# A change to a kernel

A Trainium2 kernel in raw Bass. Each change is traced through the code before it is run; then its result is given, and at the end why.

## The inputs

From the reference program:

~~~python
D_MODEL = 2048
BATCH = 1
SEQ = 256
DEPTH = 2
EPS = 1e-6
NEG = -1e30
F32 = jnp.float32
A_HEADS = 8
A_HEAD_DIM = 128
A_BLOCK = 256
A_TOPK = 3
A_QCHUNK = 64
T5_BUCKETS = 32
T5_MAX_DIST = 128
B_HEADS = 4
B_QK_DIM = 128
B_V_DIM = 256
B_CONV = 4
B_CHUNK = 64
C_HEADS = 8
C_Q_RANK = 512
C_KV_RANK = 256
C_NOPE = 128
C_ROPE = 64
C_V_DIM = 128
C_QBLOCK = 128
ROPE_THETA = 10000.0
A_W = A_HEADS * A_HEAD_DIM
B_QK_W = B_HEADS * B_QK_DIM
B_V_W = B_HEADS * B_V_DIM
C_W = C_HEADS * C_V_DIM
BRANCH_WIDTH = 1024
N_BRANCH = 3
SPLIT_SIZES = (A_W, A_W, A_W, A_W,
               B_QK_W, B_QK_W, B_V_W, B_HEADS, B_HEADS,
               B_V_W, B_V_W,
               C_Q_RANK, C_KV_RANK, C_ROPE, C_W,
               N_BRANCH * D_MODEL)
D_IN = int(sum(SPLIT_SIZES))
SPLIT_POINTS = tuple(int(v) for v in np.cumsum(SPLIT_SIZES)[:-1])
kernel_name = 'hybrid_moba_mlstm_mla_block'
_drawn_inputs = setup_inputs
def setup_inputs(seed: int = 0) -> dict:
    key = jax.random.key(seed)
    ks = jax.random.split(key, 17)
    nrm = jax.random.normal
    return {
        'x': nrm(ks[0], (BATCH, SEQ, D_MODEL), F32),
        'norm_gain': 1.0 + 0.02 * nrm(ks[1], (DEPTH, D_MODEL), F32),
        'w_in': nrm(ks[2], (DEPTH, D_MODEL, D_IN), F32) * D_MODEL ** -0.5,
        't5_table': 0.5 * nrm(ks[3], (T5_BUCKETS, A_HEADS), F32),
        'mlstm_conv_w': nrm(ks[4], (DEPTH, B_CONV, 2 * B_QK_W), F32) * B_CONV ** -0.5,
        'mlstm_conv_b': 0.01 * nrm(ks[5], (DEPTH, 2 * B_QK_W), F32),
        'mlstm_i_bias': 0.1 * nrm(ks[6], (DEPTH, B_HEADS), F32),
        'mlstm_f_bias': jnp.linspace(3.0, 6.0, B_HEADS, dtype=F32)[None, :] + 0.1 * nrm(ks[7], (DEPTH, B_HEADS), F32),
        'mlstm_out_norm': 1.0 + 0.02 * nrm(ks[8], (DEPTH, B_V_W), F32),
        'mla_q_norm': 1.0 + 0.02 * nrm(ks[9], (DEPTH, C_Q_RANK), F32),
        'mla_kv_norm': 1.0 + 0.02 * nrm(ks[10], (DEPTH, C_KV_RANK), F32),
        'mla_w_uq': nrm(ks[11], (DEPTH, C_Q_RANK, C_HEADS * (C_NOPE + C_ROPE)), F32) * C_Q_RANK ** -0.5,
        'mla_w_ukv': nrm(ks[12], (DEPTH, C_KV_RANK, C_HEADS * (C_NOPE + C_V_DIM)), F32) * C_KV_RANK ** -0.5,
        'w_branch': nrm(ks[13], (DEPTH, N_BRANCH, BRANCH_WIDTH, D_MODEL), F32) * BRANCH_WIDTH ** -0.5,
        'w_out': nrm(ks[14], (DEPTH, D_MODEL, D_MODEL), F32) * D_MODEL ** -0.5,
        'final_norm': 1.0 + 0.02 * nrm(ks[15], (D_MODEL,), F32),
    }
def setup_inputs(seed=0):
    import zlib
    import numpy as np
    out = dict(_drawn_inputs(seed))
    spreads = {}
    factors = {'norm_gain': 4.736,
     'mlstm_conv_b': 39.9,
     'mlstm_i_bias': 200.0,
     'mlstm_out_norm': 8.0,
     'mla_q_norm': 8.0,
     'mla_kv_norm': 8.0,
     'final_norm': 20.748}
    for name, (base, spread) in spreads.items():
        noise = np.random.default_rng([zlib.crc32(name.encode()), seed]).standard_normal(out[name].shape)
        drawn = base * np.exp(spread * noise) if base else spread * noise
        out[name] = __import__('jax').numpy.asarray(drawn.astype(out[name].dtype))
    for name, factor in factors.items():
        out[name] = (out[name] * factor).astype(out[name].dtype)
    return out
~~~

## The kernel

This version passes the check below. Parts that the changes do not touch are left out, as marked.

~~~python
import numpy as np
import concourse.bass as bass
from concourse import mybir
F32, F32R = mybir.dt.float32, mybir.dt.float32r
ALU, ACT, AX = mybir.AluOpType, mybir.ActivationFunctionType, mybir.AxisListType
P = 128
L = 2
S = 256
D = 2048
DT = D // P
EPS = 1e-6
NEG = -1e30
RING = 4
AHEAD = 3
C_A, C_B, C_H, C_U, C_C, C_G, C_M, C_O = 0, 24, 48, 80, 108, 172, 268, 316
CHUNKS = 348
G_A, G_B, G_H, G_U, G_C, G_G, G_M, G_O = 0, 3, 6, 10, 20, 28, 44, 52
WIDTHS = [3] + [4] * 11 + [3] * 4 + [4] * 40
BEFORE = [sum(WIDTHS[:g]) for g in range(len(WIDTHS) + 1)]
EARLY = [BEFORE[g] - g for g in range(len(WIDTHS) + 1)]
STRIPS, EARLIES = BEFORE[-1], EARLY[-1]
TOTAL = L * CHUNKS + RING
FREE = 1
PC_G, PC_N, PC_Q, PC_KV, PC_Y, PC_M = 0, 8, 16, 17, 18, 24
PIECES = 28
EARLY_PIECES = 6
Q_NG, Q_CONV, Q_ON, Q_QN, Q_KVN, Q_IB, Q_FB, NPAR = 0, 16, 56, 64, 68, 70, 71, 72
A_SCALE = 128 ** -0.5
C_SCALE = 192 ** -0.5
B_SCALE = 128 ** -0.5 / 4
LOG1P = [1 / 15, 1 / 13, 1 / 11, 1 / 9, 1 / 7, 1 / 5, 1 / 3]
def build(nc, w, xin, consts, params, table, onehot, out):
    bias_scratch = nc.dram_tensor("bias_scratch", (8, P * 384), F32).ap()
    x_saved_dram = nc.dram_tensor("x_saved_dram", (P, DT * S), F32).ap()
    base = 16512
    offset = [base]
    def at(name, shape, dtype, where):
        return nc.alloc_sbuf_tensor_at(name, [P, *shape] if isinstance(shape, tuple) else shape, dtype, offset=where)
    def new(name, shape, dtype=F32):
        size = 4 * int(np.prod(shape))
        t = at(name, shape, dtype, offset[0])
        offset[0] += (size + 31) // 32 * 32
        return t
    def region(size):
        where = offset[0]
        offset[0] += size
        return where
    act = new("act", (DT, 512), F32R)
    raw = new("raw", (RING, 2, 512))
    w_hi = new("w_hi", (RING, 2, 512), F32R)
    w_lo = new("w_lo", (RING, 2, 512), F32R)
# ... lines 52 to 56 left out
    bias_wide = at("bias_wide", (8, 384), F32, r1 + 4096)
# ... lines 58 to 61 left out
    merged = at("merged", (DT, S), F32, r2 + 16384)
    x_sq = at("x_sq", (DT, S), F32, r2 + 16384)
    c_sq = at("c_sq", (6, S), F32, r2 + 16384)
    g_diag = at("g_diag", (4, S), F32, r2 + 16384 + 8192)
# ... lines 66 to 68 left out
    gi = [at(f"gi{n}", (S,), F32, r3 + 1024 * n) for n in range(12)]
    qk_conv = at("qk_conv", (2, S), F32, r3)
    qk_tanh = at("qk_tanh", (2, S), F32, r3 + 2048)
    qk = at("qk", (2, S), F32, r3 + 4096)
# ... lines 73 to 89 left out
    t_log = at("t_log", (384,), F32, tp)
# ... lines 91 to 99 left out
    const = new("const", (1024,))
# ... lines 101 to 107 left out
    stats = new("stats", (2, 6))
# ... lines 109 to 112 left out
    mask, cos, sin = const[:, 256:512], const[:, 512:768], const[:, 768:1024]
    row_max, den, den_inv = small[:, 0:2], small[:, 8:10], small[:, 16:18]
    acc = nc.alloc_psum_tensor("acc", [P, 4, 512], F32)
    ps_s = nc.alloc_psum_tensor("ps_s", [P, 512], F32)
    ps_t = nc.alloc_psum_tensor("ps_t", [P, 512], F32)
    ps_o = nc.alloc_psum_tensor("ps_o", [P, 512], F32)
    ps_g = nc.alloc_psum_tensor("ps_g", [P, 512], F32)
    sem = nc.alloc_semaphore
    consts_in, params_in, table_in, x_in = sem("consts_in"), sem("params_in"), sem("table_in"), sem("x_in")
    raw_in = [sem(f"raw_in{r}") for r in range(RING)]
    hi_ready, split_ready, chunk_used = sem("hi_ready"), sem("split_ready"), sem("chunk_used")
    strip_done, carry_ready, acc_free = sem("strip_done"), sem("carry_ready"), sem("acc_free")
    piece_src, piece_hi, piece_lo = sem("piece_src"), sem("piece_hi"), sem("piece_lo")
    ones_ready, table_ready, bias_mm, bias_sb = sem("ones_ready"), sem("table_ready"), sem("bias_mm"), sem("bias_sb")
    bias_out, bias_ready = sem("bias_out"), sem("bias_ready")
    x_squared, sq_ready, x_normed, sums_ready, var_ready, std_ready, rstd_ready = (
        sem("x_squared"), sem("sq_ready"), sem("x_normed"), sem("sums_ready"), sem("var_ready"), sem("std_ready"),
# ... lines 130 to 132 left out
    th_ready, prod_ready, merged_done = sem("th_ready"), sem("prod_ready"), sem("merged_done")
    f_abs, f_exp, m_sum, m_exp, g_ready, g_cols = (
        sem("f_abs"), sem("f_exp"), sem("m_sum"), sem("m_exp"), sem("g_ready"), sem("g_cols"))
    b_tap, b_conv, b_tanh, b_vs, b_g, b_log, b_exp, b_s, b_vt_mm, b_sc, b_den, b_pt, b_ptc, b_pv, b_hn, b_out, b_kept = (
        sem(f"b_{n}") for n in ("tap", "conv", "tanh", "vs", "g", "log", "exp", "s", "vt_mm", "sc", "den", "pt", "ptc",
                                "pv", "hn", "out", "kept"))
    c_squares, l_sums, l_var, l_std, n_in, n_t, n_out = (
        sem(n) for n in ("c_squares", "l_sums", "l_var", "l_std", "n_in", "n_t", "n_out"))
# ... lines 141 to 144 left out
    stored, final_ready = sem("stored"), sem("final_ready")
    def normed(s):
        return (ev, th)[s // 4 % 2][:, s % 4]
    def gain_of(l):
        return lambda s: par_all[:, bass.ds(l * NPAR + s, 1)]
    def own_gain(s):
        return par[:, Q_NG + s:Q_NG + s + 1]
    block_cm = nc.Block()
    block = block_cm.__enter__()
    @block.sync
    def _(sp):
        sp.dma_start(onehot_sb[0:33, :], onehot).then_inc(table_in, 16)
        sp.dma_start(table_sb[0:32, :], table).then_inc(table_in, 16)
        sp.dma_start(par_all[:], params).then_inc(params_in, 16)
        sp.dma_start(raw[:, 0], w[0]).then_inc(raw_in[0], 16)
        sp.dma_start(x[:], xin).then_inc(x_in, 16)
        for r in range(1, RING):
            sp.dma_start(raw[:, r], w[r]).then_inc(raw_in[r], 16)
        sp.dma_start(const[:], consts).then_inc(consts_in, 16)
        sp.wait_ge(x_in, 16)
        sp.dma_start(x_saved_dram, x[:].rearrange("p t s -> p (t s)")).then_inc(x_saved, 16)
        with sp.Fori(1, TOTAL // RING) as turn:
            for r in range(RING):
                sp.wait_ge(split_ready, RING * turn + (r - RING + 1))
                sp.dma_start(raw[:, r], w[RING * turn + r]).then_inc(raw_in[r], 16)
        for r in range(RING):
            sp.wait_ge(raw_in[r], 16 * (TOTAL // RING))
        sp.wait_ge(final_ready, 4)
        sp.dma_start(out, merged[:]).then_inc(stored, 16)
        sp.wait_ge(x_saved, 16 * (L + 1))
        sp.wait_ge(stored, 16)
    @block.tensor
    def _(pe):
        mm = nc.tensor.matmul
        def chunk(c, free, j, operand, k0, begin, end, strips=4):
            slot = j % RING
            pe.wait_ge(split_ready, c + (j + 1))
            for s in range(strips):
                if begin:
                    pe.wait_ge(acc_free, free(s))
                for kk in range(2):
                    mm(acc[:, s, :], w_hi[:, slot, kk, s * P:(s + 1) * P], operand[:, k0 + kk, :],
                       start=begin and kk == 0, stop=False)
                    last = mm(acc[:, s, 0:S], w_lo[:, slot, kk, s * P:(s + 1) * P], operand[:, k0 + kk, 0:S],
                              start=False, stop=end and kk == 1)
                if end and s < strips - 1:
                    last.then_inc(strip_done, 1)
            last.then_inc(chunk_used, 1)
        def after_four(e, group=0):
            return lambda s: e + (4 * group + s + 1)
        def after_layer_group(e0, group):
            def free(s):
                g = max((g for g in range(group) if WIDTHS[g] > s), default=None)
                return e0 + ((s - 4 if g is None else BEFORE[g] + s) + 5)
            return free
        def causal_scores(q, k):
            n = len(q)
            for cols, qs, ks in ((slice(0, 256), slice(128, 256), slice(0, 256)),
                                 (slice(256, 384), slice(0, 128), slice(0, 128))):
                for t in range(n):
                    last = mm(ps_s[:, cols], q[t][:, qs], k[t][:, ks], start=t == 0, stop=t == n - 1)
            return last
        def transpose_probs():
            nc.tensor.transpose(ps_t[:, 0:128], probs[:, 256:384], ident)
            nc.tensor.transpose(ps_t[:, 128:256], probs[:, 0:128], ident)
            return nc.tensor.transpose(ps_t[:, 256:384], probs[:, 128:256], ident)
        def head_scores(q, k, v):
            causal_scores(q, k)
            nc.tensor.transpose(ps_g[:, 0:128], v[:, 0:128], ident)
            nc.tensor.transpose(ps_g[:, 128:256], v[:, 128:256], ident).then_inc(h_scores, 1)
        def head_transposes(count):
            pe.wait_ge(h_probs, count)
            transpose_probs().then_inc(h_pt, 1)
        def head_values(count):
            pe.wait_ge(h_ptc, count)
            mm(ps_o[:, 0:256], v_t[:, 0:128], probs_t[:, 0:256], start=True, stop=False)
            mm(ps_o[:, 128:256], v_t[:, 128:256], probs_t[:, 256:384], start=False, stop=True).then_inc(h_pv, 1)
        def sum_squares(count):
            pe.wait_ge(sq_ready, count)
            mm(ps_g[:, 0:S], ones[:], sq_sum[:, 0], start=True, stop=False)
            mm(ps_g[:, 0:S], ones[:], sq_sum[:, 1], start=False, stop=True).then_inc(sums_ready, 1)
        pe.wait_ge(table_ready, 1)
        for h in range(8):
            bank = acc[:, h, 0:384] if h < 4 else (ps_s, ps_t, ps_o, ps_g)[h - 4][:, 0:384]
            last = mm(bank, table_bc[0:33, h, :], onehot_sb[0:33, :], start=True, stop=True)
            if h < 2:
                last.then_inc((chunk_used, b_pv)[h], FREE)
        last.then_inc(bias_mm, 1)
        pe.wait_ge(bias_sb, 1)
        pe.wait_ge(consts_in, 16)
        with pe.Fori(0, L) as l:
            pieces = pe.snap(l * PIECES + FREE)
            c = pe.snap(l * CHUNKS + C_A)
            e0 = pe.snap(l * STRIPS)
            for j in range(24):
                pe.wait_ge(piece_lo, pieces + ((PC_G if j < 8 else PC_N) + j % 8 + 1) if j < 16 else pieces + PC_Q)
                chunk(c, after_layer_group(e0, j // 8), j, act, 2 * (j % 8), j % 8 == 0, j % 8 == 7,
                      strips=WIDTHS[j // 8])
                if j == 0:
                    sum_squares(l + 1)
            with pe.Fori(0, 3) as i:
                c = pe.snap(l * CHUNKS + C_B + i * 8)
                e = pe.snap(l * STRIPS + BEFORE[G_B] + 4 * i)
                for j in range(8):
                    chunk(c, after_four(e), j, act, 2 * j, j == 0, j == 7)
            pe.wait_ge(g_ready, l + 1)
            for n, rows in enumerate((gi[8], gi[10])):
                for t in range(2):
# ... lines 253 to 332 left out
            def gate_and_branch(c, e, j):
                if j < 8:
                    chunk(c, after_four(e), j, act, 2 * j, j == 0, j == 7)
                else:
                    chunk(c, after_four(e, 1), j, y_act, 2 * (j - 8), j == 8, j == 11)
# ... lines 338 to 369 left out
    def _(a):
        def split_ahead(c, j):
            m = j + AHEAD
            a.wait_ge(raw_in[m % RING], 4 * c + (16 * (m // RING) + 16))
            a.wait_ge(chunk_used, c + j + FREE)
            nc.scalar.activation(w_hi[:, m % RING], raw[:, m % RING], ACT.Copy).then_inc(hi_ready, 1)
        def empty(c, early, j, strips=4):
            for s in range(strips):
                if s < strips - 1:
                    a.wait_ge(strip_done, early + (s + 1))
                else:
                    a.wait_ge(chunk_used, c + (j + 1) + FREE)
                nc.scalar.copy(carry[:, s], acc[:, s, S:2 * S]).then_inc(carry_ready, 1)
        def gate_tanh(e):
            a.wait_ge(acc_free, e + 8)
            nc.scalar.activation(th[:], ev[:], ACT.Tanh, scale=0.5).then_inc(th_ready, 1)
        def piece(dst, src, scale=1.0):
            nc.scalar.activation(dst, src, ACT.Copy, scale=scale).then_inc(piece_hi, 1)
        def head_vt(count, z=None):
            a.wait_ge(h_scores, count)
            if z is not None:
                nc.scalar.activation(z_tanh[:], z, ACT.Tanh, scale=0.5)
            nc.scalar.copy(v_t[:], ps_g[:, 0:S])
        def exps(bias0, bias1, scale, done, sums):
            kw = ({}, {}) if not sums else (dict(accum_out=den[:, 1:2]), dict(accum_out=den[:, 0:1]))
            nc.scalar.activation(probs[:, 0:256], t_log[:, 0:256], ACT.Exp, bias=bias1, scale=scale, **kw[0])
            nc.scalar.activation(probs[:, 256:384], t_log[:, 256:384], ACT.Exp, bias=bias0, scale=scale,
                                 **kw[1]).then_inc(done, 1)
        def head_exp(count):
            a.wait_ge(h_max, count)
            exps(row_max[:, 0:1], row_max[:, 1:2], 1.0, h_exp, True)
        def head_pt(count):
            a.wait_ge(h_pt, count)
            nc.scalar.copy(probs_t[:], ps_t[:, 0:384]).then_inc(h_ptc, 1)
        def gained(k, gain, source):
            for s in range(2 * k, 2 * k + 2):
                last = nc.scalar.activation(act[:, s, 0:S], source(s), ACT.Copy, scale=gain(s))
            last.then_inc(piece_hi, 1)
        a.wait_ge(x_in, 16)
        nc.scalar.activation(x_sq[:], x[:], ACT.Square).then_inc(x_squared, 1)
        for n in range(AHEAD):
            a.wait_ge(raw_in[n], 16)
            nc.scalar.activation(w_hi[:, n], raw[:, n], ACT.Copy).then_inc(hi_ready, 1)
        a.wait_ge(params_in, 16)
        for k in range(EARLY_PIECES):
            gained(k, gain_of(0), lambda s: x[:, s])
        with a.Fori(0, L) as l:
            c = a.snap(l * CHUNKS + C_A)
            early = a.snap(l * EARLIES)
            for j in range(24):
                split_ahead(c, j)
                if j < 8 - EARLY_PIECES:
                    gained(j + EARLY_PIECES, gain_of(l), lambda s: x[:, s])
                if j == 1:
                    a.wait_ge(var_ready, l + 1)
                    nc.scalar.activation(rstd[:], rstd[:], ACT.Sqrt).then_inc(std_ready, 1)
                if j % 8 == 7:
                    empty(c, early + EARLY[j // 8], j, strips=WIDTHS[j // 8])
                if j == 4:
                    a.wait_ge(par_ready, l + 1)
                if 4 <= j < 12:
                    k = j - 4
                    a.wait_ge(x_normed, l * 8 + (k + 1))
                    a.wait_ge(chunk_used, c + (k + 1) + FREE)
                    gained(k, own_gain, normed)
                if j == 15:
                    a.wait_ge(f_abs, l + 1)
                    nc.scalar.activation(gi[2][0:4], gi[2][0:4], ACT.Exp, scale=-1.0).then_inc(f_exp, 1)
                if j == 21:
                    a.wait_ge(m_sum, l + 1)
                    nc.scalar.activation(gi[10][0:4], gi[9][0:4], ACT.Exp, scale=-1.0).then_inc(m_exp, 1)
            with a.Fori(0, 3) as i:
                c = a.snap(l * CHUNKS + C_B + i * 8)
                for j in range(8):
                    split_ahead(c, j)
                empty(c, l * EARLIES + EARLY[G_B] + 3 * i, 7)
            with a.Fori(0, 4) as i:
                c = a.snap(l * CHUNKS + C_H + i * 8)
                n = a.snap(l * 4 + i)
                cp = a.snap(i * 10 + Q_CONV)
                for j in range(8):
                    split_ahead(c, j)
                    if j == 0:
                        a.wait_ge(acc_free, l * STRIPS + (BEFORE[G_H] + 4))
                        for s in range(2):
                            last = nc.scalar.activation(
                                qk_conv[:, s], first[:, bass.ds(7 + 4 * s + i, 1), :], ACT.Identity,
                                scale=par[:, bass.ds(cp + (5 * s + 3), 1)], bias=par[:, bass.ds(cp + (5 * s + 4), 1)])
                        last.then_inc(b_tap, 1)
                    if j == 1:
                        a.wait_ge(b_conv, n + 1)
                        nc.scalar.activation(qk_tanh[:], qk_conv[:], ACT.Tanh, scale=0.5).then_inc(b_tanh, 1)
                    if j == 2:
                        a.wait_ge(b_log, n + 1)
                        exps(b_cols[:, 0, bass.ds(i, 1)], b_cols[:, 1, bass.ds(i, 1)], 1.0, b_exp, False)
                    if j == 5:
                        a.wait_ge(b_vt_mm, n + 1)
                        nc.scalar.copy(b_vt[:], ps_g[:].rearrange("p (t s) -> p t s", t=2))
                    if j == 6:
                        a.wait_ge(b_pt, n + 1)
                        nc.scalar.copy(probs_t[:], ps_t[:, 0:384]).then_inc(b_ptc, 1)
                    if j == 7:
                        a.wait_ge(b_den, n + 1)
# ... lines 473 to 570 left out
            def output(i, preparing):
                c = a.snap(l * CHUNKS + C_O + i * 8)
                for j in range(8):
                    split_ahead(c, j)
                    if preparing and 2 <= j < 2 + EARLY_PIECES:
                        gained(j - 2, gain_of(l + 1), lambda s: x[:, s])
                empty(c, l * EARLIES + EARLY[G_O] + 3 * i, 7)
                a.wait_ge(x_added, l * 4 + i + 1)
                nc.scalar.activation(sq_new[:], x[:, bass.ds(4 * i, 4), :], ACT.Square).then_inc(x_squared, 1)
# ... lines 580 to 586 left out
    def _(v):
        V = nc.vector
        def split_ahead(c, j):
            m = (j + AHEAD) % RING
            v.wait_ge(hi_ready, c + (j + AHEAD + 1))
            V.tensor_tensor(w_lo[:, m], raw[:, m], w_hi[:, m].bitcast(F32), ALU.subtract).then_inc(split_ready, 1)
        def empty(e, dst, strips=4, free=None):
            v.drain()
            if free is not None:
                v.wait_ge(*free)
            for s in range(strips):
                v.wait_ge(carry_ready, e + (s + 1))
                V.tensor_tensor(dst(s), acc[:, s:s + 1, 0:S], carry[:, s:s + 1], ALU.add).then_inc(acc_free, 1)
        def piece(count, dst, src, hi, scale=None):
            v.wait_ge(piece_hi, count)
            if scale is None:
                V.tensor_tensor(dst, src, hi.bitcast(F32), ALU.subtract).then_inc(piece_lo, 1)
            else:
                V.scalar_tensor_tensor(dst, src, scale, hi.bitcast(F32), ALU.mult, ALU.subtract).then_inc(piece_lo, 1)
        def logits(scale, bias1, bias0, count):
            v.wait_ge(h_scores, count)
            V.scalar_tensor_tensor(t_log[:, 0:256], ps_s[:, 0:256], scale, bias1, ALU.mult, ALU.add)
            V.scalar_tensor_tensor(t_log[:, 256:384], ps_s[:, 256:384], scale, bias0, ALU.mult, ALU.add)
            v.drain()
            V.tensor_reduce(row_max[:, 1:2], t_log[:, 0:256], AX.X, ALU.max, negate=True)
            V.tensor_reduce(row_max[:, 0:1], t_log[:, 256:384], AX.X, ALU.max, negate=True).then_inc(h_max, 1)
        def norm_probs(count, z, tanh):
            v.wait_ge(h_exp, count)
            V.reciprocal(den_inv, den)
            if z is not None:
                V.scalar_tensor_tensor(z_gate[:], tanh, 1.0, z, ALU.add, ALU.mult)
            v.drain()
            V.tensor_scalar(probs[:, 0:256], probs[:, 0:256], den_inv[:, 1:2], 0.5, ALU.mult, ALU.mult)
            V.tensor_scalar(probs[:, 256:384], probs[:, 256:384], den_inv[:, 0:1], 0.5, ALU.mult,
                            ALU.mult).then_inc(h_probs, 1)
        def norm_stats(count):
            v.wait_ge(sums_ready, count)
            V.tensor_scalar(rstd[:], ps_g[:, 0:S], 1.0 / D, EPS, ALU.mult, ALU.add).then_inc(var_ready, 1)
            v.wait_ge(std_ready, count)
            V.reciprocal(rstd[:], rstd[:])
            v.drain()
        V.memset(ones[:], 1.0).then_inc(h_out, FREE)
        V.memset(table_bc[32:33], NEG).then_inc(piece_lo, FREE)
        v.wait_ge(table_in, 32)
        V.tensor_copy(table_bc[0:32], table_sb[0:32].rearrange("p (h o) -> p h o", o=1).to_broadcast([32, 8, P])
                      ).then_inc(table_ready, 1)
        v.wait_ge(bias_mm, 1)
        V.tensor_copy(bias_wide[:, 0:4], acc[:, :, 0:384])
        for n, bank in enumerate((ps_s, ps_t, ps_o, ps_g)):
            last = V.tensor_copy(bias_wide[:, 4 + n], bank[:, 0:384])
        last.then_inc(bias_sb, 1)
        for _ in range(4):
            v.drain()
            V.memset(stats[:], 0.0).then_inc(acc_free, 1)
        def gained_low(k, gain, source, count):
            v.wait_ge(piece_hi, count)
            for s in range(2 * k, 2 * k + 2):
                last = V.scalar_tensor_tensor(act[:, s, S:2 * S], source(s), gain(s),
                                              act[:, s, 0:S].bitcast(F32), ALU.mult, ALU.subtract)
            last.then_inc(piece_lo, 1)
        v.wait_ge(x_squared, 1)
        V.tensor_reduce(sq_sum[:, 0], x_sq[:].rearrange("p t s -> p s t"), AX.X, ALU.add)
        V.memset(sq_sum[:, 1], 0.0).then_inc(sq_ready, 1)
        for n in range(AHEAD):
            v.wait_ge(hi_ready, n + 1)
            V.tensor_tensor(w_lo[:, n], raw[:, n], w_hi[:, n].bitcast(F32), ALU.subtract).then_inc(split_ready, 1)
        for k in range(EARLY_PIECES):
            gained_low(k, gain_of(0), lambda s: x[:, s], k + 1)
        with v.Fori(0, L) as l:
            pieces = v.snap(l * PIECES)
            e0 = v.snap(l * STRIPS)
            c = v.snap(l * CHUNKS + C_A)
            f_in, i_in, e_f, u_f, r_f, z_f, z2, ser, neg_m, m_b, _, one4 = (t[0:4, :] for t in gi)
            for j in range(24):
                if j % 8 == 7:
                    empty(e0 + BEFORE[j // 8], lambda s: first[:, BEFORE[j // 8] + s:BEFORE[j // 8] + s + 1],
# ... lines 663 to 668 left out
                if j < 8 - EARLY_PIECES:
                    k = j + EARLY_PIECES
                    gained_low(k, gain_of(l), lambda s: x[:, s], pieces + (k + 1))
                if j == 1:
                    v.wait_ge(sums_ready, l + 1)
                    V.tensor_scalar(rstd[:], ps_g[:, 0:S], 1.0 / D, EPS, ALU.mult, ALU.add).then_inc(var_ready, 1)
                if j == 2:
                    v.wait_ge(std_ready, l + 1)
                    V.reciprocal(rstd[:], rstd[:]).then_inc(rstd_ready, 1)
                    v.wait_ge(par_ready, l + 1)
                if 4 <= j < 12:
                    gained_low(j - 4, own_gain, normed, pieces + (8 + j - 4 + 1))
                if j == 14:
                    v.drain()
                    V.tensor_scalar(f_in, first[96:100, 0], par[96:100, Q_FB:Q_FB + 1], None, ALU.add)
                    V.tensor_scalar(i_in, first[64:68, 0], par[64:68, Q_IB:Q_IB + 1], None, ALU.add)
                    V.memset(one4, 1.0)
                    v.drain()
                    V.scalar_tensor_tensor(e_f, f_in, -1.0, f_in, ALU.mult, ALU.max).then_inc(f_abs, 1)
                if j == 16:
                    v.wait_ge(f_exp, l + 1)
# ... lines 690 to 714 left out
                if j == 20:
# ... lines 716 to 718 left out
                    V.tensor_tensor_scan(z_f, e_f, e_f, 0.0, ALU.max, ALU.max)
                    v.drain()
                    V.tensor_tensor(m_b, z_f, z2, ALU.add).then_inc(m_sum, 1)
                if j == 21:
                    v.drain()
                    V.tensor_scalar(neg_m, z_f, -1.0, None, ALU.mult)
                    V.tensor_tensor(g_diag[0:4], e_f.rearrange("p (o s) -> p o s", o=1).to_broadcast([4, 4, S]),
                                    const[0:4, 0:4].rearrange("p (h o) -> p h o", o=1).to_broadcast([4, 4, S]), ALU.mult)
                    v.wait_ge(m_exp, l + 1)
                    V.memset(stats[:], 0.0).then_inc(g_ready, 1)
            with v.Fori(0, 3) as i:
                c = v.snap(l * CHUNKS + C_B + i * 8)
                for j in range(8):
# ... lines 732 to 736 left out
            with v.Fori(0, 4) as i:
# ... lines 738 to 740 left out
                for j in range(8):
                    if j == 7:
                        empty(l * STRIPS + BEFORE[G_H] + 4 * i, lambda s: ev[:, s:s + 1], free=(gated, l * 6 + i + FREE))
                    split_ahead(c, j)
                    if j == 0:
                        v.wait_ge(b_tap, n + 1)
                        for back in range(1, 4):
# ... lines 748 to 754 left out
                        last.then_inc(b_conv, 1)
                    if j == 2:
                        v.wait_ge(b_tanh, n + 1)
                        V.scalar_tensor_tensor(qk[:], qk_tanh[:], 1.0, qk_conv[:], ALU.add, ALU.mult)
                        v.wait_ge(b_g, n + 1)
                        V.tensor_tensor(t_log[:, 0:256], ps_g[:, 0:256], mask, ALU.add)
                        V.tensor_tensor(t_log[:, 256:384], ps_g[:, 0:128], mask[:, 128:256], ALU.add).then_inc(b_log, 1)
                    if j == 4:
                        v.wait_ge(b_exp, n + 1)
                        v.wait_ge(b_s, n + 1)
# ... lines 765 to 784 left out
            def normed_head(b):
                for t in range(2):
                    last = V.tensor_scalar(b_norm[:, t], hb[:, b, t], b_mv[:, b, t, 0:1],
                                           b_var[:, 2 * b + t:2 * b + t + 1], ALU.subtract, ALU.mult)
                last.then_inc(n_in, 1)
# ... lines 790 to 844 left out
            with v.Fori(0, 4) as i:
# ... lines 846 to 849 left out
                for j in range(16):
# ... lines 851 to 860 left out
                    for u in range(2):
# ... lines 862 to 866 left out
                        if j == s + 5:
                            v.wait_ge(h_pv, h + (u + 1))
                            y = y_bc[:, 1, bass.ds(2 * i + u, 1), :]
                            V.tensor_tensor(y, ps_o[:, 0:S].rearrange("p (o s) -> p o s", o=1), y, ALU.mult).then_inc(h_out, 1)
            V.memset(merged[:], 0.0)
            def gate_and_branch(e, turn, j):
                if j == 7:
                    empty(e, lambda s: ev[:, s:s + 1], free=(merged_done, turn + FREE))
                if j == 11:
                    empty(e + 4, lambda s: ev[:, s:s + 1], free=(th_ready, turn + l * 6 + 7))
            def weight():
                v.drain()
                V.scalar_tensor_tensor(ev[:], th[:], 1.0, ev[:], ALU.add, ALU.mult).then_inc(prod_ready, 1)
# ... lines 880 to 908 left out
            def merged_low(q):
                strips = slice(4 * q, 4 * q + 4)
                piece(pieces + (PC_M + q + 1), act[:, strips, S:2 * S], merged[:, strips], act[:, strips, 0:S], scale=0.5)
            def moba_gate_and_branch(i, merging):
                c = v.snap(l * CHUNKS + C_M + i * 12)
                e = v.snap(l * STRIPS + BEFORE[G_M] + i * 8)
                turn = v.snap(l * 12 + 8 + i)
                for j in range(12):
                    gate_and_branch(e, turn, j)
                    if j == 11:
                        weight()
                    split_ahead(c, j)
                    if merging and 8 <= j < 11:
                        merged_low(j - 8)
# ... lines 923 to 927 left out
            def output(i, preparing):
# ... lines 929 to 939 left out
                for q in range(2):
                    v.wait_ge(x_squared, l * 4 + i + 2)
                    last = V.tensor_tensor(sq_sum[:], sq_sum[:], sq_new[:, 2 * q:2 * q + 2], ALU.add)
                    v.drain()
            with v.Fori(0, 3) as i:
                output(i, False)
            output(3, True)
            V.memset(stats[:], 0.0).then_inc(sq_ready, 1)
        norm_stats(L + 1)
        for q in range(4):
            for s in range(4 * q, 4 * q + 4):
                last = V.scalar_tensor_tensor(merged[:, s], x[:, s], par_all[:, L * NPAR + s:L * NPAR + s + 1], rstd[:],
                                              ALU.mult, ALU.mult)
            last.then_inc(final_ready, 1)
    @block.gpsimd
    def _(g):
        G = nc.gpsimd
        for n, free in enumerate((b_kept, merged_done, gated)):
            G.memset(b_mv[:, n], 0.0).then_inc(free, FREE)
        g.wait_ge(bias_sb, 1)
        g.dma_start(bias_scratch.rearrange("h (p m) -> p h m", p=P), bias_wide[:]).then_inc(bias_out, 16)
        g.wait_ge(bias_out, 16)
        skewed = bias_scratch[:, 127:127 + P * 383].rearrange("h (p m) -> p h m", m=383)[:, :, 0:S]
        g.dma_start(bias[:], skewed).then_inc(bias_ready, 16)
        g.wait_ge(params_in, 16)
        def merge(turn, i):
            g.wait_ge(prod_ready, turn + 1)
            G.tensor_tensor(merged[:, bass.ds(4 * i, 4), :], merged[:, bass.ds(4 * i, 4), :], ev[:],
                            ALU.add).then_inc(merged_done, 1)
        with g.Fori(0, L) as l:
# ... lines 970 to 976 left out
                for s in range(2 * k, 2 * k + 2):
                    last = G.tensor_tensor(normed(s), x[:, s], rstd[:], ALU.mult)
                last.then_inc(x_normed, 1)
            g.wait_ge(g_ready, l + 1)
            G.tensor_tensor(c_sq[:], first[:, 1:7], first[:, 1:7], ALU.mult)
            g.drain()
            G.tensor_tensor(c_sq[:, 0], c_sq[:, 0], c_sq[:, 1], ALU.add)
# ... lines 984 to 986 left out
            with g.Fori(0, 4) as i:
                n = g.snap(l * 4 + i)
                g.wait_ge(acc_free, l * STRIPS + (BEFORE[G_H] + 4))
                g.wait_ge(b_pv, n + FREE)
                g.wait_ge(g_cols, l + 1)
# ... lines 992 to 1006 left out
            with g.Fori(0, 4) as i:
                g.wait_ge(acc_free, l * STRIPS + (BEFORE[G_C] + 4))
                g.wait_ge(h_out, l * 16 + 2 * i + FREE)
                G.tensor_copy(c_in[:, 2], lat[:, bass.ds(i, 1), 2, :]).then_inc(c_r_in, 1)
                G.tensor_copy(c_in[:, 0:2], lat[:, bass.ds(i, 1), 0:2, :]).then_inc(c_q_in, 1)
            def stage(head):
                g.wait_ge(acc_free, l * STRIPS + (BEFORE[G_G] + 4))
                g.wait_ge(h_out, l * 16 + 8 + head + FREE)
                G.tensor_tensor(a_in[:], moba[:, bass.ds(head, 1)].rearrange("p o n s -> p (o n) s"), ones4,
                                ALU.mult).then_inc(a_staged, 1)
            stage(0)
            with g.Fori(0, 4) as i:
                stage(i + 1)
                merge(l * 12 + i, i)
            with g.Fori(0, 3) as i:
# ... lines 1022 to 1032 left out
    def put(m):
        nonlocal n
        k = m.shape[0] // 256
        out[n:n + k, :, :, 0:m.shape[1]] = m.reshape(k, 2, P, m.shape[1]).transpose(0, 2, 1, 3)
        n += k
# ... lines 1038 to 1041 left out
        def cols(at, k=1):
            return w[:, at:at + 128 * k]
# ... lines 1044 to 1086 left out
def kernel(**inputs):
# ... lines 1088 to 1091 left out
    def strips(vec):
        return vec.reshape(-1, P).T
# ... lines 1094 to 1118 left out
    args = [nc.dram_tensor(k, a.shape, F32, kind="ExternalInput").ap() for k, a in arrays.items()]
    args.append(nc.dram_tensor("out_t", (P, DT, S), F32, kind="ExternalOutput").ap())
# ... lines 1121 to 1124 left out
~~~

## The check

Each version is built for the chip and then run in the instruction-level simulator with its race detector on. The run must end, and the outputs must be finite and agree with the reference within bounds. A version can fail by a data race, a semaphore race, a deadlock, NaN or inf, wrong values, a read of memory that it has not written, or a refusal by the build. The simulator fills memory that was never written with NaN and refuses most reads of bytes that still belong to an earlier tile.

## Change 1, to the kernel above

~~~diff
--- before.py
+++ after.py
@@ -118,12 +118,14 @@
     ps_o = nc.alloc_psum_tensor("ps_o", [P, 512], F32)
     ps_g = nc.alloc_psum_tensor("ps_g", [P, 512], F32)
     sem = nc.alloc_semaphore
-    consts_in, params_in, table_in, x_in = sem("consts_in"), sem("params_in"), sem("table_in"), sem("x_in")
+    consts_in, params_in, table_in = sem("consts_in"), sem("params_in"), sem("table_in")
+    x_in = [sem(f"x_in{q}") for q in range(4)]
     raw_in = [sem(f"raw_in{r}") for r in range(RING)]
     hi_ready, split_ready, chunk_used = sem("hi_ready"), sem("split_ready"), sem("chunk_used")
     strip_done, carry_ready, acc_free = sem("strip_done"), sem("carry_ready"), sem("acc_free")
     piece_src, piece_hi, piece_lo = sem("piece_src"), sem("piece_hi"), sem("piece_lo")
-    ones_ready, table_ready, bias_mm, bias_sb = sem("ones_ready"), sem("table_ready"), sem("bias_mm"), sem("bias_sb")
+    ones_ready, table_ready, bias_mm, bias_sb, bias_ps = (
+        sem("ones_ready"), sem("table_ready"), sem("bias_mm"), sem("bias_sb"), sem("bias_ps"))
     bias_out, bias_ready = sem("bias_out"), sem("bias_ready")
     x_squared, sq_ready, x_normed, sums_ready, var_ready, std_ready, rstd_ready = (
         sem("x_squared"), sem("sq_ready"), sem("x_normed"), sem("sums_ready"), sem("var_ready"), sem("std_ready"),
@@ -156,12 +158,13 @@
         sp.dma_start(onehot_sb[0:33, :], onehot).then_inc(table_in, 16)
         sp.dma_start(table_sb[0:32, :], table).then_inc(table_in, 16)
         sp.dma_start(par_all[:], params).then_inc(params_in, 16)
-        sp.dma_start(raw[:, 0], w[0]).then_inc(raw_in[0], 16)
-        sp.dma_start(x[:], xin).then_inc(x_in, 16)
-        for r in range(1, RING):
+        for r in range(RING):
             sp.dma_start(raw[:, r], w[r]).then_inc(raw_in[r], 16)
+            for q in ((0, 1), (2, 3), (), ())[r]:
+                sp.dma_start(x[:, 4 * q:4 * q + 4], xin[:, 4 * q:4 * q + 4]).then_inc(x_in[q], 16)
         sp.dma_start(const[:], consts).then_inc(consts_in, 16)
-        sp.wait_ge(x_in, 16)
+        for q in range(4):
+            sp.wait_ge(x_in[q], 16)
         sp.dma_start(x_saved_dram, x[:].rearrange("p t s -> p (t s)")).then_inc(x_saved, 16)
         with sp.Fori(1, TOTAL // RING) as turn:
             for r in range(RING):
@@ -169,10 +172,11 @@
                 sp.dma_start(raw[:, r], w[RING * turn + r]).then_inc(raw_in[r], 16)
         for r in range(RING):
             sp.wait_ge(raw_in[r], 16 * (TOTAL // RING))
-        sp.wait_ge(final_ready, 4)
-        sp.dma_start(out, merged[:]).then_inc(stored, 16)
+        for q in range(4):
+            sp.wait_ge(final_ready, q + 1)
+            sp.dma_start(out[:, 4 * q:4 * q + 4], merged[:, 4 * q:4 * q + 4]).then_inc(stored, 16)
         sp.wait_ge(x_saved, 16 * (L + 1))
-        sp.wait_ge(stored, 16)
+        sp.wait_ge(stored, 64)
     @block.tensor
     def _(pe):
         mm = nc.tensor.matmul
@@ -231,7 +235,7 @@
                 last.then_inc((chunk_used, b_pv)[h], FREE)
         last.then_inc(bias_mm, 1)
         pe.wait_ge(bias_sb, 1)
-        pe.wait_ge(consts_in, 16)
+        pe.wait_ge(bias_ps, 1)
         with pe.Fori(0, L) as l:
             pieces = pe.snap(l * PIECES + FREE)
             c = pe.snap(l * CHUNKS + C_A)
@@ -240,7 +244,7 @@
                 pe.wait_ge(piece_lo, pieces + ((PC_G if j < 8 else PC_N) + j % 8 + 1) if j < 16 else pieces + PC_Q)
                 chunk(c, after_layer_group(e0, j // 8), j, act, 2 * (j % 8), j % 8 == 0, j % 8 == 7,
                       strips=WIDTHS[j // 8])
-                if j == 0:
+                if j == 1:
                     sum_squares(l + 1)
             with pe.Fori(0, 3) as i:
                 c = pe.snap(l * CHUNKS + C_B + i * 8)
@@ -405,14 +409,20 @@
             for s in range(2 * k, 2 * k + 2):
                 last = nc.scalar.activation(act[:, s, 0:S], source(s), ACT.Copy, scale=gain(s))
             last.then_inc(piece_hi, 1)
-        a.wait_ge(x_in, 16)
-        nc.scalar.activation(x_sq[:], x[:], ACT.Square).then_inc(x_squared, 1)
         for n in range(AHEAD):
             a.wait_ge(raw_in[n], 16)
             nc.scalar.activation(w_hi[:, n], raw[:, n], ACT.Copy).then_inc(hi_ready, 1)
-        a.wait_ge(params_in, 16)
-        for k in range(EARLY_PIECES):
-            gained(k, gain_of(0), lambda s: x[:, s])
+            if n == 0:
+                a.wait_ge(params_in, 16)
+            for k in ((0, 1, 2, 3), (4, 5), ())[n]:
+                a.wait_ge(x_in[k // 2], 16)
+                gained(k, gain_of(0), lambda s: x[:, s])
+        a.wait_ge(bias_mm, 1)
+        for n, bank in enumerate((ps_s, ps_t, ps_o, ps_g)):
+            last = nc.scalar.copy(bias_wide[:, 4 + n], bank[:, 0:384])
+        last.then_inc(bias_ps, 1)
+        a.wait_ge(x_in[3], 16)
+        nc.scalar.activation(x_sq[:], x[:], ACT.Square).then_inc(x_squared, 1)
         with a.Fori(0, L) as l:
             c = a.snap(l * CHUNKS + C_A)
             early = a.snap(l * EARLIES)
@@ -420,15 +430,15 @@
                 split_ahead(c, j)
                 if j < 8 - EARLY_PIECES:
                     gained(j + EARLY_PIECES, gain_of(l), lambda s: x[:, s])
-                if j == 1:
+                if j == 2:
                     a.wait_ge(var_ready, l + 1)
                     nc.scalar.activation(rstd[:], rstd[:], ACT.Sqrt).then_inc(std_ready, 1)
                 if j % 8 == 7:
                     empty(c, early + EARLY[j // 8], j, strips=WIDTHS[j // 8])
-                if j == 4:
+                if j == 5:
                     a.wait_ge(par_ready, l + 1)
-                if 4 <= j < 12:
-                    k = j - 4
+                if 5 <= j < 13:
+                    k = j - 5
                     a.wait_ge(x_normed, l * 8 + (k + 1))
                     a.wait_ge(chunk_used, c + (k + 1) + FREE)
                     gained(k, own_gain, normed)
@@ -437,6 +447,7 @@
                     nc.scalar.activation(gi[2][0:4], gi[2][0:4], ACT.Exp, scale=-1.0).then_inc(f_exp, 1)
                 if j == 21:
                     a.wait_ge(m_sum, l + 1)
+                    nc.scalar.activation(gi[8][0:4], gi[5][0:4], ACT.Copy, scale=-1.0)
                     nc.scalar.activation(gi[10][0:4], gi[9][0:4], ACT.Exp, scale=-1.0).then_inc(m_exp, 1)
             with a.Fori(0, 3) as i:
                 c = a.snap(l * CHUNKS + C_B + i * 8)
@@ -448,7 +459,8 @@
                 n = a.snap(l * 4 + i)
                 cp = a.snap(i * 10 + Q_CONV)
                 for j in range(8):
-                    split_ahead(c, j)
+                    if j > 0:
+                        split_ahead(c, j)
                     if j == 0:
                         a.wait_ge(acc_free, l * STRIPS + (BEFORE[G_H] + 4))
                         for s in range(2):
@@ -456,6 +468,7 @@
                                 qk_conv[:, s], first[:, bass.ds(7 + 4 * s + i, 1), :], ACT.Identity,
                                 scale=par[:, bass.ds(cp + (5 * s + 3), 1)], bias=par[:, bass.ds(cp + (5 * s + 4), 1)])
                         last.then_inc(b_tap, 1)
+                        split_ahead(c, j)
                     if j == 1:
                         a.wait_ge(b_conv, n + 1)
                         nc.scalar.activation(qk_tanh[:], qk_conv[:], ACT.Tanh, scale=0.5).then_inc(b_tanh, 1)
@@ -630,33 +643,30 @@
         v.wait_ge(table_in, 32)
         V.tensor_copy(table_bc[0:32], table_sb[0:32].rearrange("p (h o) -> p h o", o=1).to_broadcast([32, 8, P])
                       ).then_inc(table_ready, 1)
-        v.wait_ge(bias_mm, 1)
-        V.tensor_copy(bias_wide[:, 0:4], acc[:, :, 0:384])
-        for n, bank in enumerate((ps_s, ps_t, ps_o, ps_g)):
-            last = V.tensor_copy(bias_wide[:, 4 + n], bank[:, 0:384])
-        last.then_inc(bias_sb, 1)
-        for _ in range(4):
-            v.drain()
-            V.memset(stats[:], 0.0).then_inc(acc_free, 1)
         def gained_low(k, gain, source, count):
             v.wait_ge(piece_hi, count)
             for s in range(2 * k, 2 * k + 2):
                 last = V.scalar_tensor_tensor(act[:, s, S:2 * S], source(s), gain(s),
                                               act[:, s, 0:S].bitcast(F32), ALU.mult, ALU.subtract)
             last.then_inc(piece_lo, 1)
+        for n in range(AHEAD):
+            v.wait_ge(hi_ready, n + 1)
+            V.tensor_tensor(w_lo[:, n], raw[:, n], w_hi[:, n].bitcast(F32), ALU.subtract).then_inc(split_ready, 1)
+            for k in ((0, 1, 2, 3), (4, 5), ())[n]:
+                gained_low(k, gain_of(0), lambda s: x[:, s], k + 1)
+        v.wait_ge(bias_mm, 1)
+        V.tensor_copy(bias_wide[:, 0:4], acc[:, :, 0:384]).then_inc(bias_sb, 1)
+        for _ in range(4):
+            v.drain()
+            V.memset(stats[:], 0.0).then_inc(acc_free, 1)
         v.wait_ge(x_squared, 1)
         V.tensor_reduce(sq_sum[:, 0], x_sq[:].rearrange("p t s -> p s t"), AX.X, ALU.add)
         V.memset(sq_sum[:, 1], 0.0).then_inc(sq_ready, 1)
-        for n in range(AHEAD):
-            v.wait_ge(hi_ready, n + 1)
-            V.tensor_tensor(w_lo[:, n], raw[:, n], w_hi[:, n].bitcast(F32), ALU.subtract).then_inc(split_ready, 1)
-        for k in range(EARLY_PIECES):
-            gained_low(k, gain_of(0), lambda s: x[:, s], k + 1)
         with v.Fori(0, L) as l:
             pieces = v.snap(l * PIECES)
             e0 = v.snap(l * STRIPS)
             c = v.snap(l * CHUNKS + C_A)
-            f_in, i_in, e_f, u_f, r_f, z_f, z2, ser, neg_m, m_b, _, one4 = (t[0:4, :] for t in gi)
+            f_in, i_in, e_f, u_f, r_f, z_f, z2, ser, _, m_b, _, one4 = (t[0:4, :] for t in gi)
             for j in range(24):
                 if j % 8 == 7:
                     empty(e0 + BEFORE[j // 8], lambda s: first[:, BEFORE[j // 8] + s:BEFORE[j // 8] + s + 1],
@@ -669,15 +679,15 @@
                 if j < 8 - EARLY_PIECES:
                     k = j + EARLY_PIECES
                     gained_low(k, gain_of(l), lambda s: x[:, s], pieces + (k + 1))
-                if j == 1:
+                if j == 2:
                     v.wait_ge(sums_ready, l + 1)
                     V.tensor_scalar(rstd[:], ps_g[:, 0:S], 1.0 / D, EPS, ALU.mult, ALU.add).then_inc(var_ready, 1)
-                if j == 2:
+                if j == 3:
                     v.wait_ge(std_ready, l + 1)
                     V.reciprocal(rstd[:], rstd[:]).then_inc(rstd_ready, 1)
                     v.wait_ge(par_ready, l + 1)
-                if 4 <= j < 12:
-                    gained_low(j - 4, own_gain, normed, pieces + (8 + j - 4 + 1))
+                if 5 <= j < 13:
+                    gained_low(j - 5, own_gain, normed, pieces + (8 + j - 5 + 1))
                 if j == 14:
                     v.drain()
                     V.tensor_scalar(f_in, first[96:100, 0], par[96:100, Q_FB:Q_FB + 1], None, ALU.add)
@@ -719,13 +729,6 @@
                     V.tensor_tensor_scan(z_f, e_f, e_f, 0.0, ALU.max, ALU.max)
                     v.drain()
                     V.tensor_tensor(m_b, z_f, z2, ALU.add).then_inc(m_sum, 1)
-                if j == 21:
-                    v.drain()
-                    V.tensor_scalar(neg_m, z_f, -1.0, None, ALU.mult)
-                    V.tensor_tensor(g_diag[0:4], e_f.rearrange("p (o s) -> p o s", o=1).to_broadcast([4, 4, S]),
-                                    const[0:4, 0:4].rearrange("p (h o) -> p h o", o=1).to_broadcast([4, 4, S]), ALU.mult)
-                    v.wait_ge(m_exp, l + 1)
-                    V.memset(stats[:], 0.0).then_inc(g_ready, 1)
             with v.Fori(0, 3) as i:
                 c = v.snap(l * CHUNKS + C_B + i * 8)
                 for j in range(8):
@@ -741,7 +744,6 @@
                 for j in range(8):
                     if j == 7:
                         empty(l * STRIPS + BEFORE[G_H] + 4 * i, lambda s: ev[:, s:s + 1], free=(gated, l * 6 + i + FREE))
-                    split_ahead(c, j)
                     if j == 0:
                         v.wait_ge(b_tap, n + 1)
                         for back in range(1, 4):
@@ -755,10 +757,12 @@
                         last.then_inc(b_conv, 1)
                     if j == 2:
                         v.wait_ge(b_tanh, n + 1)
-                        V.scalar_tensor_tensor(qk[:], qk_tanh[:], 1.0, qk_conv[:], ALU.add, ALU.mult)
+                        V.scalar_tensor_tensor(qk[:], qk_tanh[:], 1.0, qk_conv[:], ALU.add, ALU.mult).then_inc(b_log, 1)
+                    split_ahead(c, j)
+                    if j == 1:
                         v.wait_ge(b_g, n + 1)
                         V.tensor_tensor(t_log[:, 0:256], ps_g[:, 0:256], mask, ALU.add)
-                        V.tensor_tensor(t_log[:, 256:384], ps_g[:, 0:128], mask[:, 128:256], ALU.add).then_inc(b_log, 1)
+                        V.tensor_tensor(t_log[:, 256:384], ps_g[:, 0:128], mask[:, 128:256], ALU.add)
                     if j == 4:
                         v.wait_ge(b_exp, n + 1)
                         v.wait_ge(b_s, n + 1)
@@ -868,7 +872,6 @@
                             v.wait_ge(h_pv, h + (u + 1))
                             y = y_bc[:, 1, bass.ds(2 * i + u, 1), :]
                             V.tensor_tensor(y, ps_o[:, 0:S].rearrange("p (o s) -> p o s", o=1), y, ALU.mult).then_inc(h_out, 1)
-            V.memset(merged[:], 0.0)
             def gate_and_branch(e, turn, j):
                 if j == 7:
                     empty(e, lambda s: ev[:, s:s + 1], free=(merged_done, turn + FREE))
@@ -957,11 +960,13 @@
         for n, free in enumerate((b_kept, merged_done, gated)):
             G.memset(b_mv[:, n], 0.0).then_inc(free, FREE)
         g.wait_ge(bias_sb, 1)
+        g.wait_ge(bias_ps, 1)
         g.dma_start(bias_scratch.rearrange("h (p m) -> p h m", p=P), bias_wide[:]).then_inc(bias_out, 16)
         g.wait_ge(bias_out, 16)
         skewed = bias_scratch[:, 127:127 + P * 383].rearrange("h (p m) -> p h m", m=383)[:, :, 0:S]
         g.dma_start(bias[:], skewed).then_inc(bias_ready, 16)
         g.wait_ge(params_in, 16)
+        g.wait_ge(consts_in, 16)
         def merge(turn, i):
             g.wait_ge(prod_ready, turn + 1)
             G.tensor_tensor(merged[:, bass.ds(4 * i, 4), :], merged[:, bass.ds(4 * i, 4), :], ev[:],
@@ -977,7 +982,10 @@
                 for s in range(2 * k, 2 * k + 2):
                     last = G.tensor_tensor(normed(s), x[:, s], rstd[:], ALU.mult)
                 last.then_inc(x_normed, 1)
-            g.wait_ge(g_ready, l + 1)
+            g.wait_ge(m_exp, l + 1)
+            G.tensor_tensor(g_diag[0:4], gi[2][0:4].rearrange("p (o s) -> p o s", o=1).to_broadcast([4, 4, S]),
+                            const[0:4, 0:4].rearrange("p (h o) -> p h o", o=1).to_broadcast([4, 4, S]),
+                            ALU.mult).then_inc(g_ready, 1)
             G.tensor_tensor(c_sq[:], first[:, 1:7], first[:, 1:7], ALU.mult)
             g.drain()
             G.tensor_tensor(c_sq[:, 0], c_sq[:, 0], c_sq[:, 1], ALU.add)
@@ -1015,6 +1023,7 @@
                 G.tensor_tensor(a_in[:], moba[:, bass.ds(head, 1)].rearrange("p o n s -> p (o n) s"), ones4,
                                 ALU.mult).then_inc(a_staged, 1)
             stage(0)
+            G.memset(merged[:], 0.0)
             with g.Fori(0, 4) as i:
                 stage(i + 1)
                 merge(l * 12 + i, i)
~~~

### Trace

1. Hunks in order.
 - Semaphores: `x_in` becomes four; `bias_ps` is new.
 - Sync: x loads in four quarters among the weight loads; the final store goes out in four quarters, `stored` to 64.
 - Tensor: `consts_in` wait replaced by `bias_ps`; `sum_squares` moves from j 0 to j 1.
 - Scalar prologue: splits and gained pieces first, then four PSUM copies into `bias_wide[:, 4:8]`, then `x_sq`.
 - Scalar layer: sqrt at j 2, normed pieces at j 5..12, `gi[8]` written here, and in group H the j 0 activation precedes the split.
 - Vector: same prologue order; `neg_m`, `g_diag`, `g_ready` leave; H splits move; `b_log` moves to the `qk` instruction; `merged` memset leaves.
 - GpSimd: waits on `bias_ps` and `consts_in`, writes `g_diag`, signals `g_ready`, memsets `merged` after `stage(0)`.

2. x quarters. Piece k uses strips 2k and 2k+1, so its quarter is k//2. Scalar runs k 0,1 after `x_in[0]`, 2,3 after `x_in[1]`, 4,5 after `x_in[2]`. `x_in[3]` precedes `x_sq` and pieces 6,7. Vector reads x behind `piece_hi` at k+1. Each quarter has its own semaphore, which answers the Trainium skill's DMA-page warning about two transfers in flight sharing one. Every read is covered.

3. Final store. `final_ready` rises 1 to 4, once per four strips of `merged`. Transfer q waits for q+1 and takes exactly strips 4q..4q+3. Four transfers give 64, and only that full total is awaited.

4. Bias banks. Which engine frees them? Vector copies `acc[:, :, 0:384]` and signals `bias_sb`; Scalar copies `ps_s, ps_t, ps_o, ps_g` and signals `bias_ps`. These are different banks, so concurrent reads do not collide. Both engines wait for `bias_mm`, PE waits for both signals, and GpSimd waits for both before `bias_scratch` is written. `acc_free` still gets its four increments after a drain. ScalarE may read PSUM as fp32, so the operands are legal.

5. Prologue counts. Vector now does splits and pieces before `bias_mm`. Scalar needs only loads for those; Vector needs `hi_ready` 1..3 and `piece_hi` 1..6. PE's bias matmuls need `table_ready`, signalled before any of this. No cycle. `piece_lo` starts with FREE from the `table_bc` memset, so PE's `pieces` offset holds.

6. Does early `act` or `w_lo` writing hit `table_bc` or `onehot_sb`? `act` and `w_lo` come from `new`. Scalar already wrote `act` with no wait on the bias work. The placement lines of the tables are left out, so nothing more is claimed.

7. Norm shift. PE runs chunk 1, then `sum_squares`. Vector j 2 waits `sums_ready`; Scalar j 2 has waited for chunks 0 and 1, then `var_ready`; Vector j 3 waits `std_ready`. PE already has splits beyond chunk 1, so it reaches the sum. Normed piece k=j-5 waits `chunk_used` c+k+1+FREE, so chunk k has been consumed before `act` strips 2k, 2k+1 are rewritten. Chunk 8 needs piece 0, made at j 5; chunk 15 needs piece 7, made at j 12. Scalar j 12 waits for chunk 11, which needs piece 3 from j 8. Vector's count is pieces+8+k+1. Nothing circular.

8. Gate terms. The tuple puts `z_f` at gi 5, the old `neg_m` at gi 8, `m_b` at 9. Scalar waits `m_sum`, signalled after the drained `z_f`, writes gi 8 as -gi 5, then gi 10, and signals `m_exp`. GpSimd waits `m_exp`, reads gi 2 and writes `g_diag`; PE waits `g_ready`. Both gi 8 and gi 10 precede `m_exp` in Scalar's order.

9. Who overwrites gi 2 while GpSimd may read it? `qk_tanh` sits at r3+2048, which is gi 2 and 3. Scalar writes it at H j 1, after `split_ahead(c, 1)` waited for the first H chunk. PE issues that chunk after `pe.wait_ge(g_ready, l + 1)`. Ordered. `qk_conv` covers gi 0 and 1, last used by Vector before `m_sum`; the `acc_free` wait covers them.

10. Constants. PE no longer waits `consts_in`. GpSimd does, before `g_ready`, and PE passes `g_ready` before H. Vector's printed mask read at H j 1 follows `b_g`, a PE signal. The order is carried along; the omitted middle of the PE code is not claimed.

11. Group H. Turn n: Scalar j 0 writes `qk_conv` and signals `b_tap`; Vector j 0 convolves and signals `b_conv`, then splits; Scalar j 1 splits, writes tanh, signals; Vector j 1 splits, waits `b_g`, writes `t_log`; j 2 writes `qk` with `b_log`. Scalar's exps wait `b_log`, and `t_log` precedes it on Vector's FIFO. The next turn's `qk_conv` write follows Scalar's wait on `b_log` n+1, so Vector's read has ended. Could `b_g` come too late? When Vector waits, chunks 0..4 of the turn are split; PE would stall if the signal followed chunk 5, and that line is left out.

12. `merged` memset against other users. The region also holds `x_sq`, `c_sq` and `g_diag`. `stage(0)` waits `acc_free` at BEFORE[G_G]+4 and `h_out` l*16+8+FREE, so all eight C heads are finished. The printed earlier users are done by then.

13. `merged` memset against the first `merge`. The memset signals nothing; `stage(1)` follows, then a wait on `prod_ready`, then an in-place add over strips 0..3. Does a semaphore chain carry the memset to that add? `a_staged` of `stage(0)` comes before the memset. That of `stage(1)` comes after it, but no printed line ties it to the first `prod_ready`. No drain is printed, though `c_sq` uses one for a direct dependency. The Trainium skill says GpSimd queues are strict FIFO and each core serves its own 16 partitions; both instructions keep partition to partition, so the cross-core stale read it warns of does not arise. `stage(1)` also stands between, waiting for a whole head. On the machine the bytes are zeroed first; how strictly the detector judges this pair remains the doubt. Later merges are chained through `merged_done`, `ev` and `prod_ready`.

14. Weighing. No certain fault was found on any printed schedule. The riskiest new access is the `merged` memset on GpSimd before `merge`, closed by FIFO order on the same cores with `stage(i + 1)` in between rather than by a semaphore. A data race reported there is the likeliest failure. The forecast is a pass, with moderate confidence.

Verdict before the run: it passes the check (chance of passing: 60 in 100).

### Result

The version failed with a data race.

~~~text
RaceCondition: Single-core race (core 0)
READ(merged_61) without proper synchronization with prior op WRITE(merged_61) which is Pool instruction #70, but this READ is only synchronized with Pool instructions through #69.
Prior Instruction I-6791 :  PL Memset out=[dt.float32@merged_61_set:[[4096, 128], [1, 4096]]] mode=Const constant=0 
Current Instruction I-6821 :  PL TensorTensor out=[dt.float32@merged_61_set:R[Pool_tmp_6828][[4096, 128], [1, 1024]]] in=[dt.float32@merged_61_set:R[Pool_tmp_6828][[4096, 128], [1, 1024]], dt.float32@ev_96_set:[[1024, 128], [1, 1024]]] op=AluOpType.add  update:S[merged_done]++1
~~~

## Trying a fix

Step 13 of the trace found this pair: Pool instruction #70 is `G.memset(merged[:], 0.0)`, and the rejected READ is the add in `merge`, ordered only through #69. The repair must order the memset before every merge; one drain ahead of the loop supplies that.

~~~diff
--- before.py
+++ after.py
@@ -1025,4 +1025,5 @@
             stage(0)
             G.memset(merged[:], 0.0)
+            g.drain()
             with g.Fori(0, 4) as i:
                 stage(i + 1)
~~~

The drain follows the memset and precedes every `stage(i + 1)` and `merge`, as `g.drain()` already does between the `c_sq` product and the add that reads it. No semaphore count, wait or byte of memory changes, and the drain waits only for earlier GpSimd work, so no cycle arises. The remaining risk is a second fault in what the failed run never reached: the later merges, the second layer or the four final stores. Their printed waits look complete, so a pass is likely. Chance of passing: 86 in 100.

The patched version passed the check.

The run confirms that one drain ends the reported race and that no second one follows in the simulator; the patched version was not run on a chip. The patch cures the fault with one missing order and keeps every part of the change. It gives up any overlap between the memset and the product of `stage(1)`. The hunks passed together, so none is proven alone.

## Why change 1 failed

The check's rule: a Pool read of bytes that an earlier Pool instruction wrote must be synchronized with that write; issue order alone does not count. In the passing kernel Vector did the memset, and `weight()` runs `v.drain()` before the instruction that increments `prod_ready`, so the wait in `merge` covered it. The PSUM page of the Trainium skill says that a drain waits for the engine to go idle.

On a chip, harm is not shown (not run). Both operands cover 128 partitions from the same start, so each core reads what it wrote; the GPSIMD page says a core starts the next instruction when it finishes its share, and warns only of different cores. Checker and page differ in reach here.

The trace in hindsight. Step 13 reached the pair and left the detector's view of it as a doubt; step 14 named a data race there as the likeliest failure, yet forecast a pass. Step 13 noted that "no printed line ties it to the first `prod_ready`" and that no drain is printed, yet rested on "On the machine the bytes are zeroed first". Step 14 repeated it: "closed by FIFO order on the same cores". That answers for the machine, while the check includes a race detector.

Step 13 even cited the `g.drain()` between the `c_sq` product and the add that reads it, on the same engine and partitions. That line should have decided the forecast. The removed `V.memset(merged[:], 0.0)` also had a cover to list: `v.drain()` in `weight()` before `prod_ready`. Step 13 looked for a semaphore chain but did not ask what the old one was.

The deciding counts of steps 2, 3, 5 and 7 hold, and the patched version passed with them unchanged.

To carry over. When a write moves onto the engine that later reads its bytes, look for a drain between them, or for an increment by that write or by a later compute instruction of its engine that the reader's wait covers, directly or through other engines; an increment by an instruction before the write, and queue order, do not satisfy the race detector.
